# A change to a kernel

A Trainium2 kernel in Tile. Each change is traced through the code before it is run; then its result is given, and at the end why.

## The inputs

From the reference program:

~~~python
D_MODEL = 2048
BATCH = 1
SEQ = 512
DEPTH = 1
DEC_BATCH = 8
DEC_SEQ = 4
PAST_LEN = 2048
PAGE_SIZE = 128
RMS_EPS = 1e-6
MIX_WIDTH = D_MODEL
HGRN_EXPAND = 128
HGRN_VAL_WIDTH = MIX_WIDTH // 2
HGRN_HEADS = HGRN_VAL_WIDTH // HGRN_EXPAND
HGRN_DK = HGRN_EXPAND
HGRN_DV = HGRN_VAL_WIDTH // HGRN_HEADS
HGRN_KEY_WIDTH = HGRN_HEADS * HGRN_DK
HGRN_CHUNK = 16
SWA_WIDTH = MIX_WIDTH - HGRN_VAL_WIDTH
SWA_HEAD_DIM = 64
SWA_HEADS = SWA_WIDTH // SWA_HEAD_DIM
SWA_KV_HEADS = 2
SWA_GROUP = SWA_HEADS // SWA_KV_HEADS
SWA_KV_WIDTH = SWA_KV_HEADS * SWA_HEAD_DIM
SWA_WINDOW = 128
REL_BUCKETS = 32
REL_MAX_EXACT = REL_BUCKETS // 2
REL_MAX_DIST = 128
N_MEM = 256
MEM_HEADS = 4
MEM_HEAD_DIM = 128
MEM_WIDTH = MEM_HEADS * MEM_HEAD_DIM
FFN_HIDDEN = -(-8 * D_MODEL // (3 * 256)) * 256
IN_SIZES = (HGRN_KEY_WIDTH, HGRN_KEY_WIDTH, HGRN_VAL_WIDTH, HGRN_VAL_WIDTH,
            SWA_WIDTH, SWA_KV_WIDTH, SWA_KV_WIDTH)
IN_WIDTH = sum(IN_SIZES)
~~~

The reference program's inputs, by name, type and shape:

~~~text
x_prompt: float32 [1, 512, 2048]
x_sample: float32 [8, 4, 2048]
state_hgrn: float32 [1, 8, 8, 128, 128]
cache_swa_k: float32 [1, 8, 128, 2, 64]
cache_swa_v: float32 [1, 8, 128, 2, 64]
cache_mem_k: float32 [1, 8, 256, 4, 128]
cache_mem_v: float32 [1, 8, 256, 4, 128]
mem_prompt: float32 [1, 256, 2048]
norm_mix_w: float32 [1, 2048]
w_in: float32 [1, 2048, 5376]
hgrn_lb_logits: float32 [2, 1024]
hgrn_onorm_w: float32 [1, 128]
swa_sinks: float32 [1, 16]
rel_bias: float32 [32, 16]
w_out: float32 [1, 2048, 2048]
norm_xattn_w: float32 [1, 2048]
mem_norm_w: float32 [1, 2048]
w_mq: float32 [1, 2048, 512]
w_mk: float32 [1, 2048, 512]
w_mv: float32 [1, 2048, 512]
w_mo: float32 [1, 512, 2048]
norm_ffn_w: float32 [1, 2048]
w_gate: float32 [1, 2048, 5632]
w_up: float32 [1, 2048, 5632]
w_down: float32 [1, 5632, 2048]
norm_final_w: float32 [2048]
~~~

## The kernel

This version passes the check below. Parts that the changes do not touch are left out, as marked.

~~~python
import math
from collections import deque
from contextlib import ExitStack
from itertools import chain, count, cycle
import concourse.bass as bass
import concourse.tile as tile
from concourse import mybir
from concourse._compat import with_exitstack
F32 = mybir.dt.float32
F32R = mybir.dt.float32r
U8 = mybir.dt.uint8
AF = mybir.ActivationFunctionType
# ... lines 13 to 16 left out
P = 128
D = 2048
KD = D // P
TP = 512
DB, DS = 8, 4
TS = DB * DS
TT = TP + TS
# ... lines 24 to 27 left out
NM = 256
MH = 4
MW = MH * P
# ... lines 31 to 33 left out
WCH = 8
HALF = ((0, TT // 2), (TT // 2, TT))
XH = ((0, 256), (256, TT))
KORD = tuple(range(8, 16)) + tuple(range(8))
SPLIT = ALU.subtract
@with_exitstack
def hybrid_step(ctx: ExitStack, tc: tile.TileContext, a):
    nc = tc.nc
    dma = nc.sync.dma_start
    dma2 = nc.gpsimd.dma_start
    def pool(name, bufs=1, **kw):
        return ctx.enter_context(tc.tile_pool(name=name, bufs=bufs, **kw))
    cst = pool("cst")
    wst = pool("wst", bufs=2)
    big = pool("big")
    xn_ctx = ctx.enter_context(ExitStack())
    xnp = xn_ctx.enter_context(tc.tile_pool(name="xnp", bufs=1, side="right"))
    ps_acc = pool("ps_acc", bufs=2, space=PSUM)
    ps_s = pool("ps_s", space=PSUM)
    dpool = pool("dpool", space=DRAM)
    def ps(name, tag="t"):
        return ps_s.tile([P, 512], F32, tag=tag, name=name, bufs=2 if tag == "s" else 1)
    def acc_tile(name):
        return ps_acc.tile([P, 2, 512], F32, tag="acc", name=name)
# ... lines 58 to 65 left out
    def rsqrt(out, v, t, preload=True):
# ... lines 67 to 72 left out
        nc.vector.scalar_tensor_tensor(out, t, 1.5, out, ALU.add, ALU.mult)
    VEC, VT = {}, {}
    def load_vecs(rows_in, name, parts, eng):
        n = sum(x.shape[0] for _, x in parts)
        row = rows_in.tile([n, P], F32, name=name + "_row")
        r0 = 0
        for nm, src in parts:
            eng(row[r0 : r0 + src.shape[0], :], src)
            VEC[nm] = (name, r0)
            r0 += src.shape[0]
# ... lines 83 to 88 left out
    def vcol(nm, k):
        t, c = VEC[nm]
        return VT[t][:, c + k : c + k + 1]
# ... lines 92 to 94 left out
    def load_part(w, k0, n, n0, width=P):
        m = n * width
        raw = wst.tile([P, WCH * P], F32, tag="raw", name="wraw", bufs=3)
        src = w[k0 * P : (k0 + n) * P, n0 : n0 + width]
        dma(
            raw[:, :m].rearrange("p (k n) -> p k n", n=width),
            src.rearrange("(k p) n -> p k n", p=P),
        )
        hi = wst.tile([P, WCH * P], F32R, tag="hi", name="whi")
        lo = wst.tile([P, WCH * P], F32R, tag="lo", name="wlo")
        cs = [slice(j * width, (j + 1) * width) for j in range(n)]
        for s in cs if width == MW else (slice(0, m),):
            nc.scalar.copy(hi[:, s], raw[:, s])
            nc.vector.tensor_tensor(lo[:, s], raw[:, s], hi[:, s].bitcast(F32), SPLIT)
        return [(hi[:, s], lo[:, s]) for s in cs]
    def stream(w, kr0, chunks, n0, width=P):
        for c0, n in chunks:
            for j, part in enumerate(load_part(w, kr0 + c0, n, n0, width)):
                yield c0 + j, *part
    CK = ((8, 8), (0, 8))
    def gemm(acc, w, kr0, chunks, n0, xs, cols, parts=None):
        n = sum(c for _, c in chunks)
        for j, (k, hi, lo) in enumerate(parts or stream(w, kr0, chunks, n0)):
            xh, xl = xs[k][:2]
            for wt, xt, first, last in (
                (hi, xh, j == 0, False),
                (hi, xl, False, False),
                (lo, xh, False, j == n - 1),
            ):
                for i, (b, e) in enumerate(cols):
                    nc.tensor.matmul(
                        acc[:, i, : e - b], wt, xt[:, b:e], start=first, stop=last
                    )
    def halves(t):
        return t.rearrange("p (a c) -> p a c", a=2)
    def xgroups():
        out = []
        for g in range(4):
            xh = xnp.tile([P, 4, TT], F32R, tag=f"xh{g}", name=f"xh{g}")
            xl = xnp.tile([P, 4, TT], F32R, tag=f"xl{g}", name=f"xl{g}")
            out += [(xh[:, j], xl[:, j], xh, xl) for j in range(4)]
        return out
    R = big.tile([P, TT], F32, tag="R", name="R1")
# ... lines 138 to 140 left out
    xT_d = dpool.tile([P, KD, TT], F32, name="xT_d")
# ... lines 142 to 146 left out
    with tc.tile_pool(name="ini", bufs=1) as ini:
        load_vecs(ini, "vec0", [("mix", rows(a["norm_mix_w"]))], dma)
        relx = ini.tile([33, NH], F32, name="relx")
        nc.gpsimd.memset(relx[32:33], 1.0)
        dma2(relx[:32], a["rel_bias"])
        oh = ini.tile([33, 3 * P], F32, name="oh")
        dma2(oh, a["c_oh"])
# ... lines 154 to 157 left out
        dma(xsa, a["x_sample"].rearrange("b t d -> (b t) d"))
        for c in (2, 3, 0, 1):
            xas[c] = ini.tile([P, 4, DC], F32, name=f"xa{c}")
            dma(xas[c], xp[:, :, c * DC : (c + 1) * DC])
            if c == 2:
                first_w = stream(w_in, 0, CK, C_SK)
                first_part = next(first_w)
        pt = ps("xs_ps").rearrange("p (k t) -> p k t", k=KD)
        for k in range(KD):
            nc.tensor.transpose(pt[:, k], xsa[:, k * P : (k + 1) * P], ident[:TS, :TS])
        xss = ini.tile([P, KD, TS], F32, name="xss")
        nc.scalar.copy(xss, pt)
        dma2(xT_d[:, :, TP:], xss)
        xsw = ini.tile([P, KD, TS], F32, name="xsw")
        nc.vector.tensor_tensor(
            xsw, pt, vcols("mix", 0, KD)[:, :, None].to_broadcast([P, KD, TS]), ALU.mult
        )
        for g in (2, 3, 0, 1):
            _, _, xh, xl = xn1[4 * g]
            src = xsw[:, 4 * g : 4 * g + 4]
            nc.scalar.copy(xh[:, :, TP:], src)
            nc.vector.tensor_tensor(
                xl[:, :, TP:], src, xh[:, :, TP:].bitcast(F32), SPLIT
            )
        for n, k in enumerate(KORD):
            pt = ps("xt_ps", ("s", "s", "o")[n % 3])
            xa = xas[k // 4]
            for t in range(4):
                xt_ins = nc.tensor.transpose(
                    pt[:, t * P : (t + 1) * P], xa[:, t, (k % 4) * P : (k % 4 + 1) * P], ident
                )
            xh, xl = (x[:, :TP] for x in xn1[k][:2])
            xh_ins = nc.scalar.activation(xh, pt, AF.Copy, scale=vcol("mix", k))
            xl_ins = nc.vector.scalar_tensor_tensor(
                xl, pt, vcol("mix", k), xh.bitcast(F32), ALU.mult, SPLIT
            )
            xsp = ini.tile([P, TP], F32, tag="xsp", name="xsp", bufs=9)
            if n % 3 == 2:
                nc.vector.tensor_copy(xsp, pt)
            else:
                nc.scalar.copy(xsp, pt)
            spill = dma2(xT_d[:, k, :TP], xsp)
        def first_norm():
# ... lines 201 to 213 left out
            nc.vector.tensor_reduce(v1, ssp, AX.X, ALU.add)
            nc.vector.tensor_scalar(v1, v1, 1.0 / D, EPS, ALU.mult, ALU.add)
# ... lines 216 to 229 left out
            nc.vector.tensor_copy(R[:, :TP], pt)
            nc.vector.tensor_copy(R[:, TP:], pt2[:, :TS])
# ... lines 232 to 234 left out
        es_ = ini.tile([NH, 3 * P], F32, name="e_sb")
        nc.scalar.copy(es_, pe[:NH, : 3 * P])
        e_d = dpool.tile([NH, 3 * P], F32, name="e_d")
        dma2(e_d, es_)
        with tc.issue_after(xh_ins.ins), tc.issue_after(xl_ins.ins):
            first_norm()
        with tc.issue_after(spill.ins):
            mf = ini.tile([P, 8, P // 2], F32, name="mf")
            dma2(mf, a["c_masks"])
            nc.gpsimd.tensor_copy(masks, mf)
            load_vecs(
                ini,
                "vec1",
                [
                    ("xat", rows(a["norm_xattn_w"])),
                    ("mem", rows(a["mem_norm_w"])),
                    ("ffn", rows(a["norm_ffn_w"])),
                    ("fin", a["norm_final_w"].rearrange("(k p) -> k p", p=P)),
                    ("lb", rows(a["hgrn_lb_logits"])),
                    ("on", a["hgrn_onorm_w"]),
                ],
                dma2,
            )
    M = [big.tile([P, 4, TT], F32, tag=f"res{g}", name=f"mix{g}") for g in range(4)]
    def mixt(k):
        return M[k // 4][:, k % 4, :]
    def in_tile(n0, parts=None):
        acc = acc_tile("in_ps")
        gemm(acc, w_in, 0, CK, n0, xn1, HALF, parts)
        return acc[:, :, : TT // 2]
# ... lines 265 to 273 stand in the diff
            before = now
        yield from before
    wparts = parts_ahead()
    def add_in(name, n0, done):
        wants.extend((w_in, n0, k0, n, P) for k0, n in CK)
        def run():
            acc = acc_tile("in_ps")
            for j in range(KD):
                k, hi, lo = next(wparts)
                xh, xl = xn1[k][:2]
                for wt, xt, at in ((hi, xh, 0), (hi, xl, 1), (lo, xh, 2)):
                    for i, (b, e) in enumerate(HALF):
                        nc.tensor.matmul(
                            acc[:, i, : e - b], wt, xt[:, b:e],
                            start=j + at == 0, stop=j == KD - 1 and at == 2,
                        )
                    yield
            done(acc[:, :, : TT // 2])
            made.add(name)
        line.append(run())
    def draw(n):
        while n > 0 and line:
            try:
                next(line[0])
                n -= 1
            except StopIteration:
                line.popleft()
    def need(name):
        while name not in made:
            draw(1)
    HD = 64
    NB = TP // P
    def softmax(s, w, keys, n, pool_, tag):
        nm = pool_.tile([P, n], F32, tag=tag + "nm", name=tag + "nm", bufs=3)
        den = pool_.tile([P, n], F32, tag=tag + "den", name=tag + "den", bufs=3)
        nc.vector.tensor_reduce(nm, s[:, :, w], AX.X, ALU.max, negate=True)
# ... lines 310 to 319 left out
    hg_ctx = ExitStack()
    hg = hg_ctx.enter_context(tc.tile_pool(name="hg", bufs=1))
    hgs = hg_ctx.enter_context(tc.tile_pool(name="hgs", bufs=1))
    sc_ctx = ExitStack()
    sc = sc_ctx.enter_context(tc.tile_pool(name="swc", bufs=1))
    swp_ctx = ExitStack()
    sw = swp_ctx.enter_context(tc.tile_pool(name="swp", bufs=1))
    flip = sw.tile([P, P], F32, name="flip")
    dma2(flip, a["c_flip"])
    sinks = sw.tile([P, NH], F32, name="sinks")
    dma2(sinks, a["swa_sinks"].to_broadcast([P, NH]))
    kA = hg.tile([P, TT], F32, tag="q", name="kA")
    nc.vector.tensor_tensor(halves(kA), in_tile(C_SK, chain([first_part], first_w)), halves(R), ALU.mult)
    ksm = sc.tile([P, TS], F32, name="ksm")
    nc.scalar.copy(ksm, kA[:, TP:TT])
    vT = hg.tile([P, TT], F32, tag="vT", name="svT", bufs=2)
    nc.vector.tensor_tensor(halves(vT), in_tile(C_SV), halves(R), ALU.mult)
    krow, vrow = (hg.tile([P, NB, P], F32, tag=t, name=n) for t, n in (("kn", "krow"), ("vn", "vrow")))
    for dst, src in ((krow, kA), (vrow, vT)):
        pt = ps("v_ps")
        for b in range(NB):
            nc.tensor.transpose(pt[:, b * P : (b + 1) * P], src[:, b * P : (b + 1) * P], ident)
        nc.scalar.copy(dst, pt.rearrange("p (b d) -> p b d", b=NB))
    kz = sw.tile([P, KV, 2, TP], F32, name="kz")
# ... lines 344 to 352 left out
    dma2(kz[HD:, 0, 1], kz[:HD, 0, 0])
    dma2(kz[:HD, 1, 0], kz[HD:, 1, 1])
# ... lines 355 to 357 left out
    for kv in range(KV):
        c0 = HD * (1 + 2 * kv)
        nc.scalar.copy(vpad[:, :, c0 : c0 + HD], pv4[:, :, kv])
    for nm, x in (("p_swa_k", krow), ("p_swa_v", vrow)):
        dma2(a[nm][0, 0].rearrange("t v d -> t (v d)"), x[:, NB - 1])
    pn = ps("n_ps")
    nc.tensor.transpose(pn[:TS, P : 2 * P], kA[:, TP:TT], ident)
    nc.tensor.transpose(pn[:TS, 2 * P : 3 * P], vT[:, TP:TT], ident)
    knew = sc.tile([TS, P], F32, name="knew")
    nc.scalar.copy(knew, pn[:TS, P : 2 * P])
    vnew = sc.tile([P, 2, P], F32, name="vnew")
    nc.gpsimd.memset(vnew, 0.0)
    nc.scalar.copy(vnew[:TS, 0], pn[:TS, 2 * P : 3 * P])
# ... lines 371 to 373 left out
    def swa_tile(i):
        bias_of[i] = sw.tile([P, 2, 2 * P], F32, tag="bias", name="bias", bufs=2)
        src = e_d[:]
        dma2(
            bias_of[i],
            bass.AP(
                tensor=src.tensor, offset=src.offset + 2 * i * 3 * P,
# ... lines 381 to 383 left out
    def swa_q(i):
        def done(acc):
            nc.vector.scalar_tensor_tensor(
                halves(mixt(i)), acc, HD**-0.5, halves(R), ALU.mult, ALU.mult
            )
        add_in(("sq", i), C_SQ + i * P, done)
    def swa_scores(i, qb):
        kv, nk = i // 4, min(qb + 1, 2) * P
        k0 = (NB - 1 - qb) * P
        sp = ps("s_ps", "s")[:, : 2 * nk].rearrange("p (h k) -> p h k", h=2)
        nc.tensor.matmul(
            sp, mixt(i)[:, qb * P : (qb + 1) * P], kz[:, kv, :, k0 : k0 + nk],
# ... lines 396 to 401 left out
        nc.vector.tensor_tensor(s[:, :, keys], sp, bias_of[i][:, :, :nk], ALU.add)
        softmax(s, slice(0, nk + 1), keys, 2, sw, "w")
    def swa_turn(i, qb):
# ... lines 405 to 415 left out
        pT = sw.tile([P, 4, P], F32, tag="pT", name="pT", bufs=2)
        nc.scalar.copy(
# ... lines 418 to 420 left out
    def swa_values(i, qb):
        kv, nb = i // 4, min(qb + 1, 2)
        pT = p_of.pop((i, qb))
        if qb == 0:
            po_of[i] = ps("o_ps", "o")
        po = po_of[i]
        for j in range(2 * nb):
            kb, par = j // 2, j % 2
            v0 = HD * (1 + 2 * kv - par)
            nc.tensor.matmul(
                po[:, qb * P : (qb + 1) * P], vpad[:, qb - kb, v0 : v0 + P], pT[:, j],
                start=(j == 0), stop=(j == 2 * nb - 1),
            )
        if qb == NB - 1:
            nc.scalar.copy(mixt(8 + i)[:, :TP], po)
    eh = hg.tile([P, H, H], F32, name="eh")
    dma2(eh, a["c_eh"])
    m32 = hg.tile([TS, DB], F32, name="m32")
    dma2(m32, a["c_m32"])
    mq = hg.tile([P, DB, TS], F32, name="mq")
    dma2(mq, a["c_mq"])
# ... lines 442 to 453 left out
    nc.vector.tensor_scalar(hml, lb, -0.5, 0.5, ALU.mult, ALU.add)
    nc.vector.tensor_add(lb, lb, hml)
    onh = hg.tile([P, 1], F32, name="onh")
    nc.vector.tensor_scalar(onh, vcol("on", 0), 0.5, None, ALU.mult)
# ... lines 458 to 465 left out
    dma2(sel4, a["c_sel4"])
# ... lines 467 to 488 left out
        for nm, c0, done in (
            ("f", C_F, done_f), ("q", C_Q, done_q), ("v", C_I, done_v), ("g", C_G, done_g)
        ):
# ... lines 492 to 494 left out
    mem_ctx = ExitStack()
    keep = {}
    def others():
        yield from swa_sample()
        mkp = mem_ctx.enter_context(tc.tile_pool(name="mkp", bufs=1, side="right"))
        keep["kmT"] = mkp.tile([P, MH, NM], F32, name="kmT")
        keep["vm"] = mkp.tile([P, NMT, MW], F32, name="vm_")
        yield from memory_kv(keep["kmT"], keep["vm"])
    pieces = others()
    at = [None]
    def step(acc=None):
# ... lines 506 to 511 left out
    def add_mkv(nm):
        w = a[nm][0]
        wants.extend((w, 0, c, 2, MW) for c in range(0, KD, 2))
        def run():
# ... lines 516 to 519 left out
            for j in range(KD):
                k, hi, lo = next(wparts)
# ... lines 522 to 529 left out
    units = [(i, qb) for i in range(8) for qb in range(NB)]
# ... lines 531 to 556 left out
    def swa_sample():
# ... lines 558 to 563 left out
        ohs = sw.tile([34, DS, P + 4 * TS], F32, tag="t4", name="ohs")
# ... lines 565 to 602 left out
        qbd = sw.tile([P, DB, DS, 2, NH], F32, tag="t4", name="qbd")
        nc.gpsimd.memset(qbd, 0.0)
        for kv in range(KV):
            kr = slice(kv * HD, (kv + 1) * HD)
            for par in range(2):
                src = (sqs if kv == par else sqw)[kr, 4 * kv : 4 * kv + 4]
                src = src.rearrange("p i (j b t) -> p b j t i", b=2, t=DS)
# ... lines 610 to 620 left out
        for j2 in range(2):
            sp = ps("ss_ps", "s")[:, : 2 * (P + TS)].rearrange("p (j k) -> p j k", j=2)
# ... lines 623 to 644 left out
        pT = sw.tile([P, 2, 4, DS, 2, NH], F32, tag="t5", name="spT")
# ... lines 646 to 652 left out
        for w in range(2):
            yield
            po = ps("so_ps", "o")
# ... lines 656 to 665 left out
            for par in range(2):
                kv = par ^ w
# ... lines 668 to 678 left out
    NMT = NM // P
# ... lines 680 to 731 left out
    def hgrn_head(h):
# ... lines 733 to 746 left out
        for lv in range(8):
# ... lines 748 to 790 left out
            if lv == 2:
                tots = hgs.tile([P, DB], F32, tag="tots", name="tots")
                nc.vector.tensor_copy(tots, nt[:, TP // 4 : TT // 4])
            tot = nt
            draw(6)
        qm = hgs.tile([P, DB, TS], F32, tag="qm", name="qm")
        nc.gpsimd.tensor_tensor(
            qm, qp[:, None, TP:TT].to_broadcast([P, DB, TS]), mq, ALU.mult
        )
        need(("v", h))
        vT = heads_in["v"]
        vn = hg.tile([P, NB, P], F32, tag="vn", name="vn")
        kn = hg.tile([P, NB, P], F32, tag="kn", name="kn")
        pm = ps("hm_ps", "o")
        for j, dst, src in ((1, vn, vT), (0, kn, kp)):
            pt = ps("ht_ps")
            for b in range(NB):
                c = slice(b * P, (b + 1) * P)
                nc.tensor.transpose(pt[:, c], src[:, c], ident)
            nc.tensor.transpose(pm[:TS, j * P : (j + 1) * P], src[:, TP:TT], ident)
            nc.scalar.copy(dst, pt.rearrange("p (b t) -> p b t", b=NB))
            nc.scalar.copy(sn[:TS, j], pm[:TS, j * P : (j + 1) * P])
            draw(6)
# ... lines 814 to 822 left out
        for b in range(NB):
            c = slice(b * P, (b + 1) * P)
            nc.tensor.matmul(pk[:, c], kn[:, b], vn[:, b], start=True, stop=True)
        nc.vector.tensor_copy(S[:, 0], pk[:, :P])
        for b in range(1, NB):
            nc.vector.scalar_tensor_tensor(
                S[:, b], S[:, b - 1], tot[:, b : b + 1], pk[:, b * P : (b + 1) * P],
                ALU.mult, ALU.add,
            )
        dma2(a["p_state"][0, 0, h], S[:, NB - 1])
        po = ps("ho_ps", "s")
        for b in range(NB):
            c = slice(b * P, (b + 1) * P)
            nc.tensor.matmul(po[:, c], vn[:, b], A[:, b], start=(b == 0), stop=False)
        draw(4)
        for b in range(1, NB):
            c = slice(b * P, (b + 1) * P)
            nc.tensor.matmul(po[:, c], S[:, b - 1], qp[:, c], start=False, stop=(b == NB - 1))
# ... lines 841 to 850 left out
        nc.scalar.copy(os_, pos[:, :P])
        draw(5)
# ... lines 853 to 855 left out
        nc.scalar.activation(sq[:, :TP], po, AF.Square)
        nc.scalar.activation(sq[:, TP:], pst[:, :TS], AF.Square)
        o = mixt(h)
        nc.scalar.copy(o[:, :TP], po)
        nc.scalar.copy(o[:, TP:], pst[:, :TS])
        draw(6)
        for j in range(2):
# ... lines 863 to 868 left out
            nc.vector.tensor_tensor(
                s0[:, js], s0[:, js], pu.rearrange("p (b e) -> p b e", b=4), ALU.add
            )
            draw(6)
        dma2(a["s_state"][0, :, h].rearrange("b c e -> c b e"), s0)
        for c in (slice(0, TP), slice(TP, TT)):
# ... lines 875 to 879 left out
        need(("g", h))
# ... lines 881 to 883 left out
    while at[0] != ():
        step()
    kmT, vm_ = keep["kmT"], keep["vm"]
    hn = hg_ctx.enter_context(tc.tile_pool(name="hn", bufs=1))
    sel = hn.tile([P, H, P], F32, name="sel")
    dma2(sel, a["c_sel"])
# ... lines 890 to 892 left out
    def head_norms(r8):
        v8 = hn.tile([H, TT], F32, tag="v8", name="v8")
        nc.vector.tensor_scalar(v8, ss8, 1.0 / P, EPS, ALU.mult, ALU.add)
# ... lines 896 to 900 left out
    for g in (2, 3, 0, 1):
        for k in range(4 * g, 4 * g + 4):
            if k >= H:
                break
            x = mixt(k)
            r8 = r8s[int(k == H - 1)]
            for c in (slice(0, TP), slice(TP, TT)):
# ... lines 908 to 911 left out
        for j in range(0, 4, 2):
            _, _, xh, xl = xmix[4 * g]
            x = M[g][:, j : j + 2]
            nc.scalar.copy(xh[:, j : j + 2], x)
            nc.vector.tensor_tensor(
                xl[:, j : j + 2], x, xh[:, j : j + 2].bitcast(F32), SPLIT
            )
    X = [big.tile([P, 4, TT], F32, tag=f"res{g}", name=f"x{g}") for g in range(4)]
    def xt(k):
        return X[k // 4][:, k % 4, :]
    def sumsq(sq_sum, x, first, cols=slice(0, TT)):
        if first:
# ... lines 924 to 929 left out
    def split_w(x, k, nm, pair, cols=slice(0, TT)):
        xh, xl = pair[:2]
        nc.scalar.activation(xh[:, cols], x, AF.Copy, scale=vcol(nm, k))
        nc.vector.scalar_tensor_tensor(
            xl[:, cols], x, vcol(nm, k), xh[:, cols].bitcast(F32), ALU.mult, SPLIT
        )
    def norm_rows(out, sums):
        for (b, e), s in zip(HALF, sums):
# ... lines 938 to 940 left out
                nc.tensor.matmul(pt, ones, s[:, u], start=u == 0, stop=u == n - 1)
            v = small.tile([P, TT], F32, tag="nv", name="nv", bufs=1)[:, : TT // 2]
            nc.vector.tensor_scalar(v, pt, 1.0 / D, EPS, ALU.mult, ALU.add)
            t = small.tile([P, TT], F32, tag="sqt", name="nt", bufs=2)[:, : TT // 2]
            rsqrt(out[:, b:e], v, t)
    hg_ctx.close()
    post = pool("post")
    small = post
    w_out = a["w_out"][0]
    S2 = post.tile([P, TT], F32, tag="SS", name="S2")
    wo_ctx = ExitStack()
    wo = wo_ctx.enter_context(tc.tile_pool(name="wo", bufs=1))
    for o in KORD:
        xr = wo.tile([P, TT], F32, tag="xr", name="xr", bufs=2)
        dma2(xr, xT_d[:, o])
        acc = acc_tile("out_ps")
        gemm(acc, w_out, 0, CK, o * P, xmix, HALF)
        nc.vector.tensor_tensor(
            halves(xt(o)), acc[:, :, : TT // 2], halves(xr), ALU.add
        )
        sumsq(S2, xt(o), o == KORD[0])
    wo_ctx.close()
    xn2 = xgroups()
    for k in KORD:
        split_w(xt(k), k, "xat", xn2[k])
    R2 = big.tile([P, TT], F32, tag="R", name="R2")
    ox_ctx = ExitStack()
    oxp = ox_ctx.enter_context(tc.tile_pool(name="oxp", bufs=1))
    xa_ctx = ExitStack()
    xa = xa_ctx.enter_context(tc.tile_pool(name="xa", bufs=1))
# ... lines 971 to 981 stand in the diff
        den = xa.tile([P, n], F32, tag=tag + "d", name="xden", bufs=2)
        nc.vector.tensor_reduce(mx, sp, AX.X, ALU.max)
        nc.vector.tensor_scalar(mx, mx, -QS, None, ALU.mult)
        for j in range(n):
            nc.scalar.activation(
                p[:, j], sp[:, j], AF.Exp, bias=mx[:, j : j + 1], scale=QS,
                accum_out=den[:, j : j + 1],
            )
        nc.vector.reciprocal(den, den)
        for j in range(n):
            nc.vector.tensor_scalar(p[:, j], p[:, j], den[:, j : j + 1], None, ALU.mult)
    def put_ox(h, cols, src):
        for half, (b, e) in enumerate(HALF):
            c0, c1 = max(b, cols.start), min(e, cols.stop)
            if c0 < c1:
                xh, xl = (x[:, c0 - b : c1 - b] for x in ox[half][h])
                y = src[:, c0 - cols.start : c1 - cols.start]
                nc.scalar.copy(xh, y)
                nc.vector.tensor_tensor(xl, y, xh.bitcast(F32), SPLIT)
    mqx = xa.tile([P, DB, TS], F32, name="mqx")
    dma2(mqx, a["c_mq"])
# ... lines 1003 to 1022 stand in the diff
                nc.tensor.transpose(tp[:, hs], kn[:, hs], ident)
            kx = xa.tile([P, MH, P], F32, tag="kx", name="xkx", bufs=2)
            nc.scalar.copy(kx, tp.rearrange("p (h m) -> p h m", h=MH))
            return kx
        def scores(b, m, kx):
            for h in range(MH):
                nc.tensor.matmul(
                    sp[h * TS : (h + 1) * TS, m * P : (m + 1) * P], qms[:, h, b], kx[:, h],
                    start=(b == 0 and m == 0), stop=(b == DB - 1 and m == NMT - 1),
                    skip_group_check=True,
# ... lines 1033 to 1040 stand in the diff
                before = b, m, kx
        yield
        scores(*before)
        p_ = xa.tile([P, 1, NM], F32, tag="p", name="ps_", bufs=2)
        xsoftmax(p_, sp[:, None, :NM], 1, "y")
        yield
        tp = ps("xst_ps")
        for m in range(NMT):
            nc.tensor.transpose(
                tp[:, m * P : (m + 1) * P], p_[:, 0, m * P : (m + 1) * P], ident
            )
# ... lines 1052 to 1058 stand in the diff
                pm.rearrange("p m h r -> p (m h) r"),
                pT.rearrange("p m (h r) -> p (m h) r", h=MH),
# ... lines 1061 to 1072 stand in the diff
        os_ = xa.tile([P, P], F32, name="xos")
        nc.vector.tensor_copy(os_, po[:, :P])
        tp = ps("xot_ps")
        nc.tensor.transpose(tp[:, :P], os_, ident)
        for h in range(MH):
# ... lines 1078 to 1113 stand in the diff
        xsoftmax(p_, sp, 2, "x")
    def x_turn(h, half):
        tp, p_ = ps("xt_ps"), xp_of.pop((h, half))
        for m in range(NMT):
            for t in range(2):
                nc.tensor.transpose(
                    tp[:, (2 * m + t) * P : (2 * m + t + 1) * P],
                    p_[:, t, m * P : (m + 1) * P],
                    ident,
                )
        xpT_of[h, half] = pT = xa.tile([P, NMT, 2 * P], F32, tag="pT", name="pT", bufs=2)
        nc.scalar.copy(pT, tp.rearrange("p (m q) -> p m q", m=NMT))
    def x_values(h, half):
        po, pT = ps("xo_ps", "o"), xpT_of.pop((h, half))
        for m in range(NMT):
            nc.tensor.matmul(
                po[:, : 2 * P], vm_[:, m, h * P : (h + 1) * P], pT[:, m],
                start=(m == 0), stop=(m == NMT - 1),
            )
# ... lines 1133 to 1158 stand in the diff
    def group(p, tag, name, dt=F32, shape=(P, 4, TT)):
        return p.tile(list(shape), dt, tag=tag, name=name)
    def ops_tiles(p, tag, name):
        return group(p, tag, name, F32R, (P, KH, HT))
    def split(hi, lo, src):
        return (
            nc.scalar.copy(hi, src),
            nc.vector.tensor_tensor(lo, src, hi.bitcast(F32), SPLIT),
        )
    x3_d = dpool.tile([P, KD, TT], F32, name="x3_d")
    h_d = dpool.tile([P, FF // P, TT], F32, name="h_d")
    fops = {}
    def x_ops(n, q):
        fops[q] = [ops_tiles(xnp, f"x{c}{n}", q + c) for c in "hl"]
    x_ops(0, "B11")
    x_ops(1, "B21")
    def ffn_w(out, o, t):
        nc.scalar.activation(out, xt(o)[:, t], AF.Copy, scale=vcol("ffn", o))
# ... lines 1177 to 1191 stand in the diff
                    for wt, xt_, at in ((hi, xh, 0), (hi, xl, 1), (lo, xh, 2)):
                        nc.tensor.matmul(
                            acc[:, u, :HT], wt[:, s], xt_,
                            start=k + at == 0, stop=k == MH - 1 and at == 2,
                        )
# ... lines 1197 to 1260 stand in the diff
    ap_ctx.close()
    ox_ctx.close()
    w_gate, w_up, w_down = a["w_gate"][0], a["w_up"][0], a["w_down"][0]
    ws = pool("ws")
    raws = count()
    def unit(w1, w2, n0, m, ops, done, hook=None, loaded=None, summed=None):
        c = m * P
        n = w1.shape[1]
        def load(w):
            p = ws if next(raws) % 3 == 2 else ws0
            t = p.tile([P, 2 * WCH * P], F32, tag="raw", name="sraw")
            t = t.rearrange("p (k c) -> p k c", k=n)
            dma(t, w[:, :, n0 : n0 + 2 * c])
            return t[:, :, :c], t[:, :, c:]
        def comb(x, y, op):
            t = wst.tile([P, WCH * P], F32, tag="raw", name="scomb", bufs=3)
            t = t.rearrange("p (k c) -> p k c", k=n)
            return t, nc.gpsimd.tensor_tensor(t, x, y, op)
        A11, A21 = load(w1)
        A12, A22 = load(w2)
        if loaded:
            loaded()
        S1, _ = comb(A21, A22, ALU.add)
        S2, _ = comb(S1, A11, SPLIT)
        S3, last = comb(A21, A11, SPLIT)
        if summed:
            with tc.issue_after(last.ins):
                summed()
        for i, (q, src) in enumerate((
            ("B11", A11), ("B21", A12), ("T2", S2), ("T1", S1),
            ("T3", S3), ("B22", None), ("T4", A22),
        )):
            if src is None:
                src, _ = comb(A12, S2, SPLIT)
            hi = wst.tile([P, WCH * P], F32R, tag="hi", name="shi")
            lo = wst.tile([P, WCH * P], F32R, tag="lo", name="slo")
            hi, lo = (t.rearrange("p (k c) -> p k c", k=n) for t in (hi, lo))
            ins = split(hi, lo, src)
# ... lines 1299 to 1301 left out
            xh, xl = ops(q)
            if q == "T1":
                accs = [ps("s5_ps", "s")[:, :HT] for p in range(m)]
            else:
                acc = acc_tile("s_ps")
                accs = [acc[:, p, :HT] for p in range(m)]
            for p in range(m):
                s = slice(p * P, (p + 1) * P)
                for k in range(n):
                    for wt, xt_, at in ((hi, xh, 0), (hi, xl, 1), (lo, xh, 2)):
                        nc.tensor.matmul(
                            accs[p], wt[:, k, s], xt_[:, k],
                            start=k + at == 0, stop=k == n - 1 and at == 2,
                        )
            done(q, accs if q == "T1" else acc[:, :m, :HT])
    def add(out, x, y):
        nc.vector.tensor_tensor(out, x, y, ALU.add)
    def less(out, x, y):
        nc.vector.tensor_tensor(out, x, y, SPLIT)
    def gu_unit(w, n0, c, f, *more):
        def last(y, t):
            if f is not None:
                nc.vector.tensor_tensor(y, y, f[:, t], ALU.mult)
        def done(q, acc):
            c11, c12, c21, c22 = (c[:, i, t] for i in range(2) for t in (T0, T1))
            acc = acc[0] if q == "T1" else acc[:, 0]
            if q == "B11":
                nc.scalar.copy(c11, acc)
                nc.scalar.copy(c12, acc)
            elif q == "B21":
                add(c11, c11, acc)
            elif q == "T2":
                add(c12, c12, acc)
            elif q == "T1":
                held.append(acc)
                last(c11, T0)
            elif q == "T3":
                add(c21, c12, acc)
                add(c22, c12, acc)
                less(c22, c22, held[0])
            elif q == "B22":
                add(c12, c12, acc)
                less(c12, c12, held[0])
                last(c22, T1)
            else:
                last(c12, T1)
                add(c21, c21, acc)
                last(c21, T0)
        held = []
        unit(*w, n0, 1, fops.get, done, *more)
    DN = 4
    RING = [(xnp, t) for t in ("xl0", "xh1", "xl1", "xh3", "xl3", "xh2", "xl2")]
    ring = cycle(RING)
    NBLK = FF // P // (2 * DN)
    class Block:
        def __init__(self, f0):
            self.f0 = f0
            self.hA = group(xq, "q2", "hA")
            dma(self.hA, h_d[:, f0 : f0 + DN])
            self.ops = {}
        def load(self):
            self.hB = group(xnp, "xh0", "hB")
            dma(self.hB, h_d[:, self.f0 + DN : self.f0 + 2 * DN])
        def sources(self, i):
            b11, b12, b21, b22 = (x[:, :, t] for x in (self.hA, self.hB) for t in (T0, T1))
            sub = lambda o, x, y: nc.gpsimd.tensor_tensor(o, x, y, SPLIT)
            if i == 0:
                t1 = ws.tile([P, DN, HT], F32, tag="t1", name="t1")
                self.src = dict(B11=b11, B21=b21, T2=b11, T1=t1, T3=b12, B22=b22, T4=b21)
                sub(t1, b12, b11)
            elif i == 1:
                sub(b12, b12, b22)
            elif i == 2:
                sub(b11, b11, b12)
            else:
                sub(b21, b21, b11)
        def part(self, q):
            t = group(*next(ring), "d" + q, F32R, (P, 2, DN, HT))
            self.ops[q] = t[:, 0], t[:, 1]
            split(*self.ops[q], self.src[q])
# ... lines 1382 to 1388 left out
        def late(self, i):
            if 1 <= i <= 5:
                self.part(("T2", "T1", "T3", "B22", "T4")[i - 1])
# ... lines 1392 to 1394 left out
    def gu_rest(i):
        if i:
            n = (i - 1) // 2
            q = ("T3", "B22", "T4")[n]
            if i % 2:
                fops[q] = [
                    ops_tiles(*((big, f"res{3 - 2 * n - u}") if n < 2 else (xq, f"q{u}")), q)
# ... lines 1402 to 1404 left out
            if q == "T3":
                less(late[0][:, s], late[0][:, s], late[1][:, s])
            split(*(t[:, s] for t in fops[q]), late[n][:, s])
    for j in range(FF // P // 2):
        t = group(ws, "gu", "gu") if j % 2 or j == 0 else group(xq, "q2", "gu")
        g, u = t[:, :2], t[:, 2:]
        if j == 0:
            u = group(xq, "q2", "gu")[:, 2:]
        def gate(r):
            for _ in range(r):
# ... lines 1415 to 1417 left out
        def first_gate(i):
            if i == 2:
                norm_rows(R3, S3)
# ... lines 1421 to 1433 left out
        gu_unit(wu, 2 * j * P, u, None, *((blk.early, blk.load, summed) if end else () if j else (first_gate,)))
        for t in (T0, T1):
            nc.vector.tensor_tensor(u[:, :, t], u[:, :, t], g[:, :, t], ALU.mult)
        dma2(h_d[:, 2 * j : 2 * j + 2], u)
    load_rsqrt()
    XG = tuple((big, f"res{3 - n}") for n in range(4))
    AG = ((xq, "q0"), (xq, "q1"), (ws, "gu"))
    AQ = ("B11", "T2", "T1", "T3")
    sums = []
    def load_x():
        for o4 in range(KD // 4):
            X[o4] = group(*XG[o4], f"x3{o4}")
            dma(X[o4], x3_d[:, 4 * o4 : 4 * o4 + 4])
            if o4 < 3:
                t = group(*AG[o4], "sums", F32, (P, 4, 2, HT))
                sums.append({q: t[:, i] for i, q in enumerate(AQ)})
            else:
                tags = ((post, "sqt"), (post, "sqt"), (post, "nv"), (big, "R"))
                sums.append({
                    q: p.tile([P, 2, HT], F32, tag=t, name="sums", bufs=1 + (t == "sqt"))
                    for q, (p, t) in zip(AQ, tags)
# ... lines 1455 to 1466 left out
    def down_unit(b, o4, blk, *more):
        def done(q, acc):
            x = X[o4]
            x11, x12, x21, x22 = (x[:, 2 * i : 2 * i + 2, t] for i in range(2) for t in (T0, T1))
            y = dict(sums[o4], B21=x11, B22=x12, T4=x21)[q]
            for y, acc in zip((y[:, 0], y[:, 1]), acc) if q == "T1" else ((y, acc),):
                if b == 0 and q in AQ:
                    nc.scalar.copy(y, acc)
                else:
                    add(y, y, acc)
            if b == NBLK - 1 and o4 == KD // 4 - 1:
                for n in dict(B21=(0,), T2=(1,), T1=(2, 4), T3=(5,), B22=(3, 7), T4=(6,)).get(q, ()):
                    x_sum(o4, n, nc.gpsimd if n in (0, 4, 7) else nc.vector)
# ... lines 1480 to 1488 left out
    def last_h(i):
        if i == 2:
            hh, hl = group(xnp, "xh0", "hh", F32R), group(xq, "q2", "hl", F32R)
            hp.extend((hh[:, j], hl[:, j]) for j in range(nf))
        if i > 1 and i % 2 == 0 and i // 2 <= nf // 2:
            hr = ws.tile([P, 2, TT], F32, tag="t1", name="hr")
# ... lines 1495 to 1498 left out
    for b in range(NBLK):
        for o4 in range(KD // 4):
# ... lines 1501 to 1511 left out
            elif o4 and b == NBLK - 1:
                def late(i, o4=o4):
# ... lines 1514 to 1524 left out
    for half, (b0, e0) in enumerate(XH):
# ... lines 1526 to 1539 left out
        before = None
        for o in range(KD):
# ... lines 1542 to 1552 left out
            before = (o, xw)
# ... lines 1554 to 1673 left out
~~~

## The check

Each version is built for the chip and then run in the instruction-level simulator with its race detector on. The run must end, and the outputs must be finite and agree with the reference within bounds. A version can fail by a data race, a semaphore race, a deadlock, NaN or inf, wrong values, a read of memory that it has not written, or a refusal by the build. The simulator fills memory that was never written with NaN and refuses most reads of bytes that still belong to an earlier tile. Tile gives a tile its slot at its first write; tiles of one tag take their slots in the order in which the code first writes them, while other ready work may be reordered; a deadlock over slots is found when the kernel is built.

## Change 1, to the kernel above

~~~diff
--- before.py
+++ after.py
@@ -265,9 +265,14 @@
     line = deque()
     wants = deque()
     made = set()
-    def parts_ahead():
+    def parts_ahead(late=None):
         before = []
-        while wants:
+        for i in count():
+            if i == late:
+                yield from before
+                before = []
+            if not wants:
+                break
             w, n0, k0, n, width = wants.popleft()
             now = [(k0 + j, *p) for j, p in enumerate(load_part(w, k0, n, n0, width))]
             yield from before
@@ -971,11 +976,8 @@
     w_mq, w_mo = a["w_mq"][0], a["w_mo"][0]
     QS = P**-0.5
     ox = [
-        [
-            [p.tile([P, TT // 2], F32R, name=f"ox{c}{h}") for c in "hl"]
-            for h in range(MH)
-        ]
-        for p in (xa, oxp)
+        [[oxp.tile([P, TT // 2], F32R, name=f"ox{c}{h}{t}") for c in "hl"] for h in range(MH)]
+        for t in range(2)
     ]
     def xsoftmax(p, sp, n, tag):
         mx = xa.tile([P, n], F32, tag=tag + "m", name="xmx", bufs=2)
@@ -1003,20 +1005,17 @@
     def xsample(qs):
         ck = a["cache_mem_k"][0].rearrange("b (t p) h d -> p b t (h d)", p=P)
         cv = a["cache_mem_v"][0].rearrange("b (t p) h d -> p b t (h d)", p=P)
-        vs = [
-            xnp.tile([P, 2, NMT, MW], F32, tag=t, name="xvs") for t in ("xh2", "xl2", "xh3", "xl3")
-        ]
-        for j, v in enumerate(vs):
-            dma2(v, cv[:, 2 * j : 2 * j + 2])
+        def load(src, b):
+            t = xa.tile([P, NMT, MW], F32, tag="kv", name="xkv", bufs=3)
+            dma2(t, src[:, b])
+            return t
         sp = ps("xss_ps", "s")
         qms = xa.tile([P, MH, DB, TS], F32, name="xqm")
         for h in range(MH):
             nc.gpsimd.tensor_tensor(
                 qms[:, h], qs[:, h, None].to_broadcast([P, DB, TS]), mqx, ALU.mult
             )
-        def turned(b, m):
-            kn = xa.tile([P, MW], F32, tag="kn", name="xkn", bufs=4)
-            dma(kn, ck[:, b, m])
+        def turned(kn):
             tp = ps("xk_ps")
             for h in range(MH):
                 hs = slice(h * P, (h + 1) * P)
@@ -1033,8 +1032,9 @@
                 )
         before = None
         for b in range(DB):
+            ks = load(ck, b)
             for m in range(NMT):
-                kx = turned(b, m)
+                kx = turned(ks[:, m])
                 yield
                 if before:
                     scores(*before)
@@ -1052,7 +1052,7 @@
         pT = xa.tile([P, NMT, P], F32, tag="pT", name="pTs", bufs=2)
         nc.scalar.copy(pT, tp[:, : NMT * P].rearrange("p (m q) -> p m q", m=NMT))
         yield
-        po = ps("xso_ps", "o")
+        po = ps("xso_ps", "s")
         for b in range(DB):
             pm = xa.tile([P, NMT, MH, TS], F32, tag="pm", name="xpm", bufs=2)
             nc.gpsimd.tensor_tensor(
@@ -1061,12 +1061,13 @@
                 mqx[:, b, None, :].to_broadcast([P, NMT * MH, TS]),
                 ALU.mult,
             )
+            vs = load(cv, b)
             for m in range(NMT):
                 for h in range(MH):
                     nc.tensor.matmul(
                         po[h * TS : (h + 1) * TS, :P],
                         pm[:, m, h],
-                        vs[b // 2][:, b % 2, m, h * P : (h + 1) * P],
+                        vs[:, m, h * P : (h + 1) * P],
                         start=(b == 0 and m == 0), stop=(b == DB - 1 and m == NMT - 1),
                     )
             yield
@@ -1078,36 +1079,34 @@
             put_ox(h, slice(TP, TT), tp[:, h * TS : (h + 1) * TS])
     qx = {}
     qs = xa.tile([P, MH, TS], F32, name="qs")
-    def add_mq(h):
+    def add_mq(h, half):
         wants.extend((w_mq, h * P, k0, n, P) for k0, n in CK)
+        b0, e0 = XH[half]
         def run():
-            acc = acc_tile("mq_ps")
+            acc = acc_tile("mq_ps")[:, 0, : e0 - b0]
             for j in range(KD):
                 k, hi, lo = next(wparts)
-                xh, xl = xn2[k][:2]
+                xh, xl = (x[:, b0:e0] for x in xn2[k][:2])
                 for wt, xt_, at in ((hi, xh, 0), (hi, xl, 1), (lo, xh, 2)):
-                    for i, (b, e) in enumerate(HALF):
-                        nc.tensor.matmul(
-                            acc[:, i, : e - b], wt, xt_[:, b:e],
-                            start=j + at == 0, stop=j == KD - 1 and at == 2,
-                        )
+                    nc.tensor.matmul(
+                        acc, wt, xt_, start=j + at == 0, stop=j == KD - 1 and at == 2
+                    )
                     yield
-            if h == 0:
+            if h + half == 1 and half:
                 norm_rows(R2, [S2[:, None, b:e] for b, e in HALF])
-            qx[h] = xa.tile([P, TT], F32, tag="qx", name="qx", bufs=2)
-            nc.vector.tensor_tensor(
-                halves(qx[h]), acc[:, :, : TT // 2], halves(R2), ALU.mult
-            )
-            nc.scalar.copy(qs[:, h], qx[h][:, TP:])
-            made.add(("mq", h))
+            q = xa.tile([P, XH[1][1] - XH[1][0]], F32, tag="qx", name="qx", bufs=3)
+            qx[h, half] = q[:, : e0 - b0]
+            nc.vector.tensor_tensor(qx[h, half], acc, R2[:, b0:e0], ALU.mult)
+            if half:
+                nc.scalar.copy(qs[:, h], q[:, 2 * P :])
+            made.add(("mq", h, half))
         line.append(run())
     xp_of, xpT_of = {}, {}
     def x_scores(h, half):
-        b0 = XH[half][0]
         sp = ps("xs_ps", "s").rearrange("p (t m) -> p t m", t=2)
         for t in range(2):
             nc.tensor.matmul(
-                sp[:, t], qx[h][:, b0 + t * P : b0 + (t + 1) * P], kmT[:, h],
+                sp[:, t], qx[h, half][:, t * P : (t + 1) * P], kmT[:, h],
                 start=True, stop=True,
             )
         xp_of[h, half] = p_ = xa.tile([P, 2, NM], F32, tag="p", name="p", bufs=2)
@@ -1133,26 +1132,25 @@
         b0 = XH[half][0]
         put_ox(h, slice(b0, b0 + 2 * P), po[:, : 2 * P])
     wparts = parts_ahead()
-    for h in range(MH):
-        add_mq(h)
-    units = [(h, half) for h in range(MH) for half in range(2)]
+    units = [(h, half) for half in (1, 0) for h in range(MH)]
+    for u in units:
+        add_mq(*u)
     pieces = xsample(qs)
-    for n, u in enumerate(units + [None]):
-        if u:
-            need(("mq", u[0]))
+    def x_more(n):
+        for _ in range(n):
+            next(pieces, None)
+    for n, u in enumerate(units):
+        need(("mq", *u))
         if n:
             x_turn(*units[n - 1])
-        if u:
-            draw(2)
-            x_scores(*u)
-        draw(9)
-        for _ in range(2 if n >= 6 else 0):
-            next(pieces, None)
+            draw(4)
+        x_scores(*u)
+        draw(14)
         if n:
             x_values(*units[n - 1])
-        draw(8)
-        for _ in range(2 if n >= 6 else 0):
-            next(pieces, None)
+        for _ in range(6 if n >= MH - 1 else 0):
+            x_more(1)
+            draw(5)
     HT = TT // 2
     KH = KD // 2
     T0, T1 = slice(0, HT), slice(HT, TT)
@@ -1177,15 +1175,12 @@
     def ffn_w_less(out, o, t, y):
         nc.vector.scalar_tensor_tensor(out, xt(o)[:, t], vcol("ffn", o), y, ALU.mult, SPLIT)
     S3 = [post.tile([P, 2, HT], F32, tag=t, name=t) for t in ("SS", "SW")]
-    def add_mo(i, half, first, done, kept=None):
-        if kept is None:
-            wants.append((w_mo, 2 * i * P, 0, MH, 2 * P))
+    def add_mo(i, half, done=None):
         def run():
+            if i not in mo_w:
+                mo_w[i] = [next(wparts) for _ in range(MH)]
             acc = acc_tile("mo_ps")
-            ws_ = []
-            for k in range(MH):
-                _, hi, lo = kept[k] if kept else next(wparts)
-                ws_.append((k, hi, lo))
+            for k, hi, lo in mo_w[i]:
                 xh, xl = ox[half][k]
                 for u in range(2):
                     s = slice(u * P, (u + 1) * P)
@@ -1197,64 +1192,64 @@
                         yield
             x = X[i // 2][:, 2 * i % 4 : 2 * i % 4 + 2, (T0, T1)[half]]
             nc.vector.tensor_tensor(x, x, acc[:, :, :HT], ALU.add)
-            if first:
+            if i == 0:
                 nc.scalar.activation(S3[half], x, AF.Square)
             else:
                 t = post.tile([P, 2, HT], F32, tag="sqt", name="sqt", bufs=2)
                 nc.scalar.activation(t, x, AF.Square)
-                nc.vector.tensor_add(S3[half], S3[half], t)
-            done(i, ws_)
+                nc.gpsimd.tensor_add(S3[half], S3[half], t)
+            if done:
+                done(i)
         line.append(run())
-    last_w = {}
-    def b_parts(i, ws_):
+    mo_w, late, before = {}, [], []
+    def t_parts(i, ts):
+        for q, t in zip(("T1", "T2"), ts):
+            split(*(t[:, i] for t in fops[q]), t)
+    def ffn_parts(i):
+        b12, b22, t4 = (t[:, i] for t in late)
+        ffn_w(b12, 2 * i, T1)
+        ffn_w(b22, 2 * i + 1, T1)
         for u, q in enumerate(("B11", "B21")):
             o = 2 * i + u
-            x = xt(o)[:, T0]
             hi, lo = (t[:, i] for t in fops[q])
             ffn_w(hi, o, T0)
             nc.vector.scalar_tensor_tensor(
-                lo, x, vcol("ffn", o), hi.bitcast(F32), ALU.mult, SPLIT
-            )
-        if i >= KH - 2:
-            last_w[i] = ws_
-    wparts = parts_ahead()
-    for i in range(KH):
-        add_mo(i, 0, i == 0, b_parts)
-    while line:
-        draw(7)
-        next(pieces, None)
-    for _ in pieces:
-        pass
-    xa_ctx.close()
-    mem_ctx.close()
-    xq = ctx.enter_context(tc.tile_pool(name="xq", bufs=1, side="right"))
-    ws0 = ctx.enter_context(tc.tile_pool(name="ws0", bufs=2, side="right"))
-    late = [group(xq, f"q{n}", f"f{n}", F32, (P, KH, HT)) for n in range(3)]
-    ap_ctx = ExitStack()
-    ap = ap_ctx.enter_context(tc.tile_pool(name="ap", bufs=2))
-    def t_parts(i, ts):
-        for q, t in zip(("T1", "T2"), ts):
-            split(*(t[:, i] for t in fops[q]), t)
-    x_ops(2, "T1")
-    x_ops(3, "T2")
-    before = []
-    def t_late(i, _):
-        b12, b22, t4 = (t[:, i] for t in late)
-        t1, t2 = (ap.tile([P, HT], F32, tag=t, name=t) for t in ("t1", "t2"))
-        ffn_w(b12, 2 * i, T1)
-        ffn_w(b22, 2 * i + 1, T1)
+                lo, xt(o)[:, T0], vcol("ffn", o), hi.bitcast(F32), ALU.mult, SPLIT
+            )
+        t1 = ap.tile([P, HT], F32, tag="t1", name="t1", bufs=2)
+        t2 = ap.tile([P, HT], F32, tag="t2", name="t2")
         ffn_w_less(t1, 2 * i, T0, b12)
         nc.gpsimd.tensor_tensor(t2, b22, t1, ALU.add)
         ffn_w_less(t4, 2 * i + 1, T0, t2)
         if before:
             t_parts(*before.pop())
         before.append((i, (t1, t2)))
-        if i == KH - 1 or i < KH - 2 and i % 2 == 0:
-            dma2(x3_d[:, 2 * (i & ~1) : 2 * (i & ~1) + 4], X[i // 2])
-    wparts = parts_ahead()
-    order = (KH - 2, KH - 1, *reversed(range(KH - 2)))
-    for i in order:
-        add_mo(i, 1, i == order[0], t_late, last_w.get(i))
+        if i % 2:
+            dma2(x3_d[:, 2 * i - 2 : 2 * i + 2], X[i // 2])
+    for i in range(KH):
+        wants.append((w_mo, 2 * i * P, 0, MH, 2 * P))
+    wparts = parts_ahead(late=2)
+    add_mo(0, 1)
+    add_mo(1, 1)
+    x_turn(*units[-1])
+    while next(pieces, 0) is None:
+        pass
+    draw(14)
+    x_values(*units[-1])
+    xa_ctx.close()
+    mem_ctx.close()
+    xq = ctx.enter_context(tc.tile_pool(name="xq", bufs=1, side="right"))
+    late += [group(xq, f"q{n}", f"f{n}", F32, (P, KH, HT)) for n in range(3)]
+    ws0 = ctx.enter_context(tc.tile_pool(name="ws0", bufs=2, side="right"))
+    ap_ctx = ExitStack()
+    ap = ap_ctx.enter_context(tc.tile_pool(name="ap", bufs=1))
+    add_mo(0, 0, ffn_parts)
+    add_mo(1, 0, ffn_parts)
+    for i in range(2, KH):
+        add_mo(i, 1)
+        add_mo(i, 0, ffn_parts)
+    x_ops(2, "T1")
+    x_ops(3, "T2")
     while line:
         draw(1)
     t_parts(*before.pop())
~~~

### Trace

1. Hunks in order.
 - `parts_ahead(late=None)`: at trip `late` it yields the pending part before loading another. Touches `wst` tags "raw" (3 slots), "hi" and "lo" (2 each).
 - `ox`: all 16 tiles are now in `oxp`, with names that carry `t`.
 - `xsample`: the `xvs` tiles in `xnp` and tag "kn" go; tag "kv" (3 slots) in `xa` comes, loaded by `dma2`.
 - `xso_ps` moves from tag "o" to "s".
 - `add_mq(h, half)`: one bank of `acc`; "qx" becomes 3 slots of 288 columns.
 - Unit loop: all `half` 1 units first, samples interleaved from n=3.
 - `add_mo`: weights shared through `mo_w`; `S3` sum on gpsimd; `ffn_parts` merges `b_parts` and `t_late`.
 - The pool order of `xq` and `ws0` swaps; `x_ops(2..3)` move later.

2. Can `late=2` strand or overwrite a weight part? `mo_w[0]` takes four yields: trip 0 loads part 0, trip 1 loads part 1 and yields part 0. For `mo_w[1]`, trip 2 executes `yield from before` on part 1, with no part 2 loaded. Both hi/lo slots then hold parts 0 and 1. The line order is (0,1), (1,1), (0,0), (1,0), (2,1). Only (2,1) resumes the generator, which then loads part 2 into part 0's slot and part 3 into part 1's. All readers of parts 0 and 1 are already emitted by then. For `mo_w[3]`, part 4 is loaded after (2,0), the last reader of part 2. At `mo_w[7]`, `wants` is empty: break, then the final `yield from before`. Without the `late` stop, part 2 would have wanted a held slot; the stop closes that.

3. Does the earlier generator leave `wants` dirty? Sixteen mq parts are queued, two per unit. At n=7 `need(("mq", 3, 0))` runs until that unit is made, so all 16 are popped before the w_mo entries are appended. The new generator starts on w_mo only.

4. Column arithmetic in `add_mq`. XH is (0,256) and (256,544), so widths are 256 and 288. `acc[:, 0, :288]` is 1152 bytes, inside one 2 KiB bank, with one `start` per group; the Trainium skill says `first_mm` clears the whole bank, and no other group shares it. For half 1, `q[:, 2 * P :]` is columns 512..544, 32 wide, matching `qs[:, h]`. `x_scores` takes `t*P`, t=0,1, within 256 columns. `h + half == 1 and half` means (0,1), the first unit: `R2` is made before its first use.

5. Is "qx" at 3 slots enough? Per trip the draws are 4 + 14 (14 alone at n=0, plus 30 from n=3), against 48 yields per unit. After `need`, the generator is about one yield into unit n+1; 1+48 is about 49, so unit n+1 finishes and n+2 barely begins. Live tiles: n and n+1. It fits.

6. When does `xsample` read `qs`? First call is at n=3, after `need(("mq", 3, 1))`, so all four `qs[:, h]` are written. Calls: 16 yields in the b,m loops, one after, one after the softmax, one after `pTs`, then 8: 27 yields, the end at call 28. Trips n=3..7 make 30 calls, so it finishes in n=7; extra calls return None. The later `while next(pieces, 0) is None` gets 0 at once.

7. PSUM slots. `xss_ps` holds one "s" slot from n=3 to call 18 (n=5). `x_scores` at n=4 and n=5 use the other one in turn, since slots come from a free pool. `xso_ps` is first written at call 20 (n=6), after `xss_ps` was last read; it is held to call 28, with only `x_scores(7)` needing the other slot. Had it stayed on "o" (one slot), `x_values(6)` in n=7 would wait on a tile finished only afterwards; the move to "s" prevents that wait. Tag "t" tiles are each copied out before the next is written.

8. `xa` slots "p" and "pT". Call 18 writes `ps_` while `p(5)` is live: two slots. At n=6 `x_turn(5)` frees `p(5)` before `x_scores(6)` writes; `ps_` is freed by call 19. `pTs` lives from call 19 to 27; `pT(5)` was used by `x_values(5)` before it, and `pT(6)` takes the other slot. No stall.

9. "kv" shapes: `src[:, b]` is [P, 2, 512], as is the tile. `turned(ks[:, m])` gets [P, 512]; `vs[:, m, h*P..]` is [P, 128]. At most a few loads are live, each released by emitted reads. Both are plain DMAs from the gpsimd queue.

10. Are all `ox` values written before `add_mo` reads? `add_mo(0,1)` is first drawn by `draw(14)`, after the samples ended and after `x_values` of all half 1 units (n=4 was the last). `ox[1]` covers columns 272..544: units 256..512 plus samples 512..544. `ox[0]` needs the half 0 units too; (0,0) is added after the final `x_values(*units[-1])`. Columns 256..272 come from half 1 units. Complete.

11. `ffn_parts(i)` needs T1 of tiles 2i, 2i+1: (i,1) precedes (i,0) for every i. `fops["T1"]` is read by `t_parts` only in draws after `x_ops(3, "T2")`; `late` is filled before any such draw. `before` holds one t1/t2 pair; tag "t1" has 2 slots, "t2" the one of pool `ap`. `x3_d` at odd i stores `2*i-2 : 2*i+2`, both halves of both pairs done: for i=1 the last is (1,0). The final `before.pop()` handles i=7. `S3[half]` is initialised at i=0 for each half. `nc.gpsimd.tensor_add` sees SBUF operands only; legal against the PSUM ban.

12. Do xh0..xl3 of `xnp` still hold `xn2`? All mq units are emitted before any `fops` write, so the tile releases order them. `mkp` closes after the last `x_values`.

13. Space. In the `ap` phase, bytes per partition: wst 7×4096 = 28672; big 2176 + 4×8704 = 36992; post 5×2176 = 10880; oxp 16×1088 = 17408; ap 3×1088 = 3264; xnp 69632; xq 26112; ws0 16384. Total 209344 against about 212,800, leaving about 3,500 for `cst` and anything unseen. The unchanged later phase swaps oxp+ap (20672) for `ws` (8192+4352+8704 = 21248), so the passing version already reaches 209920; the `ap` phase is 576 lower. The lines allocating `cst` are left out, so the remainder cannot be closed. The `xa` phase has about 36 KiB for `xa` and 8192 for `mkp`, near 208 KB in decimal, below this peak.

14. Weighing: no ordering, slot or index fault was found. The riskiest new access is the held weight pair in `mo_w`, closed by `if i == late: yield from before`. The `xso_ps` accumulation across units is closed by tag "s" having a second slot. The one open point is the space left for `cst`. The forecast is that the version passes, with a refusal over space as the leading alternative.

Verdict before the run: it passes the check (chance of passing: 82 in 100).

### Result

The version passed the check.

## Why change 1 passed

A near version deadlocked:

~~~text
DeadlockException: Deadlock detected!
Tile oxh0_10089 (needed by I-10320, InstTensorCopy from kernel.py::1001) is waiting for a slot of tag 'oxh0' (without tag= or offset=, a tile's tag is its name) of pool 'oxp' (bufs=1); all of that tag's slots are held by oxh0_10081.
Tile xo_ps_10406 (needed by I-10407, InstMatmult from kernel.py::1128) is waiting for a slot of tag 'o' of pool 'ps_s' (bufs=1); all of that tag's slots are held by xo_ps_10315.
Tile pT_10624 (needed by I-10625, InstTensorCopy from kernel.py::1124) is waiting for a slot of tag 'pT' (without tag= or offset=, a tile's tag is its name) of pool 'xa' (bufs=2); all of that tag's slots are held by pT_10373, pT_10464.
[cut]
~~~

From that version to this one:

~~~diff
--- before.py
+++ after.py
@@ -977,6 +977,6 @@
     QS = P**-0.5
     ox = [
-        [[oxp.tile([P, TT // 2], F32R, name=f"ox{c}{h}") for c in "hl"] for h in range(MH)]
-        for _ in range(2)
+        [[oxp.tile([P, TT // 2], F32R, name=f"ox{c}{h}{t}") for c in "hl"] for h in range(MH)]
+        for t in range(2)
     ]
     def xsoftmax(p, sp, n, tag):
~~~

The easiest place to break is having all sixteen `ox` tiles in `oxp`, opened with `bufs=1`. The old code put the two halves in separate pools through `for p in (xa, oxp)`, so equal names could not meet. With one pool, only `{t}` in `name=f"ox{c}{h}{t}"` keeps `ox[0][h]` and `ox[1][h]` on different tags. The message states the rule: without `tag=` or `offset=`, a tile's tag is its name.

The near version lacks `{t}`. A unit of `half` 1 covers columns 256 to 512, across the `HALF` border at 272, so `put_ox` writes `ox[0][h]` and then `ox[1][h]`. The second needs the slot of `oxh0`, which the first holds. The first is likely `oxh0_10081`, the waiter `oxh0_10089`, blocked at I-10320, an InstTensorCopy that fits `nc.scalar.copy(xh, y)`. `ox[0]` is released only after `add_mo(i, 0, ...)`, which comes after this write. It also needs columns from the `half` 0 units.

The `xo_ps` and `pT` waits likely follow: the blocked copy keeps `xo_ps_10315`, so the next `x_values` cannot start and its `pT` tiles stay held. Here each of the sixteen names has its own slot.

On a chip. No chip run of this version is shown, and a pass in the simulator leaves that open.

The trace in hindsight. The forecast was right, but the place the near version shows was not tested. Step 1 saw "names that carry `t`"; step 10 checked only that every `ox` column is written ("Complete"), not that sixteen tiles in one pool have sixteen tags.

Step 3 is false: "At n=7 `need(("mq", 3, 0))` runs until that unit is made". From n=3 a trip draws 4 + 14 + 30 = 48, starting one yield into the next unit, so unit (3, 0) is made in n=6 and that `need` returns at once. All 16 parts are still popped.

Step 1 is also false where it says "The pool order of `xq` and `ws0` swaps": both versions open `xq` before `ws0`, and only the line that makes the `late` tiles moves between them.

The sums of step 13 recount: 209344 bytes, about 3,500 below about 212,800. The build's acceptance settles the left-out `cst` doubt. Step 7's wait on tag "o" was not run.

To carry over. When a change moves tiles from two pools into one, list each tile's tag (its name if no `tag=` or `offset=` is given) against `bufs`, and check that no two tiles live together share a tag with too few slots.
